# A change to a kernel

A Trainium2 kernel in raw Bass. Each change is traced through the code before it is run; then its result is given, and at the end why.

## The inputs

From the reference program:

~~~python
D_MODEL = 2048
BATCH = 1
SEQ = 256
DEPTH = 1
D_MIX = D_MODEL
D_CONV = D_MIX // 2
CONV_HEADS = 16
D_POOL = D_MIX - D_CONV
POOL_WINDOWS = (2, 4, 8, 16)
N_POOL_GROUPS = len(POOL_WINDOWS)
POOL_GROUP_DIM = D_POOL // N_POOL_GROUPS
CONV_WIDTH = 3
D_IN_PROJ = 3 * D_CONV + D_POOL
D_FF = 4 * D_MODEL
EPS = 1e-6
kernel_name = "hybrid_shortconv_pool_sqrelu_trunk"
_drawn_inputs = setup_inputs
def setup_inputs(seed: int = 0) -> dict:
    key = jax.random.key(seed)
    ks = jax.random.split(key, 12)
    f32 = jnp.float32
    x = jax.random.normal(ks[0], (BATCH, SEQ, D_MODEL), f32)
    w_in = jax.random.normal(ks[1], (DEPTH, D_MODEL, D_IN_PROJ), f32) * D_MODEL ** -0.5
    conv_w = jax.random.normal(ks[2], (DEPTH, CONV_WIDTH, D_CONV), f32) * CONV_WIDTH ** -0.5
    pool_w = jax.random.normal(ks[3], (DEPTH, N_POOL_GROUPS, POOL_GROUP_DIM, POOL_GROUP_DIM), f32) * POOL_GROUP_DIM ** -0.5
    pool_scale = 1.0 + 0.1 * jax.random.normal(ks[4], (DEPTH, D_POOL), f32)
    w_out = jax.random.normal(ks[5], (DEPTH, D_MIX, D_MODEL), f32) * D_MIX ** -0.5
    norm_mix = 1.0 + 0.05 * jax.random.normal(ks[6], (DEPTH, D_MODEL), f32)
    norm_mlp = 1.0 + 0.05 * jax.random.normal(ks[7], (DEPTH, D_MODEL), f32)
    w_up = jax.random.normal(ks[8], (DEPTH, D_MODEL, D_FF), f32) * D_MODEL ** -0.5
    w_down = jax.random.normal(ks[9], (DEPTH, D_FF, D_MODEL), f32) * D_FF ** -0.5
    norm_final = 1.0 + 0.05 * jax.random.normal(ks[10], (D_MODEL,), f32)
    return {"x": x, "w_in": w_in, "conv_w": conv_w, "pool_w": pool_w, "pool_scale": pool_scale,
            "w_out": w_out, "norm_mix": norm_mix, "norm_mlp": norm_mlp, "w_up": w_up,
            "w_down": w_down, "norm_final": norm_final}
def setup_inputs(seed=0):
    import zlib
    import numpy as np
    out = dict(_drawn_inputs(seed))
    spreads = {}
    factors = {}
    for name, (base, spread) in spreads.items():
        noise = np.random.default_rng([zlib.crc32(name.encode()), seed]).standard_normal(out[name].shape)
        drawn = base * np.exp(spread * noise) if base else spread * noise
        out[name] = __import__('jax').numpy.asarray(drawn.astype(out[name].dtype))
    for name, factor in factors.items():
        out[name] = (out[name] * factor).astype(out[name].dtype)
    return out
~~~

## The kernel

This version passes the check below. Parts that the changes do not touch are left out, as marked.

~~~python
import concourse.bass as bass
from concourse import mybir
from contextlib import ExitStack
import numpy as np
D = 2048
S = 256
P = 128
D_CONV = D_POOL = D // 2
WINDOWS = (2, 4, 8, 16)
GROUP = D_POOL // len(WINDOWS)
D_FF = 4 * D
EPS = 1e-6
KT = D // P
NT = 4
BLOCK_COLS = NT * P
CHUNKS = 4
CK = KT // CHUNKS
CHUNK_W = CK * BLOCK_COLS
IN_BLOCKS = (3 * D_CONV + D_POOL) // BLOCK_COLS
OUT_BLOCKS = D // BLOCK_COLS
FIRST_OUT = IN_BLOCKS
FIRST_UP = FIRST_OUT + OUT_BLOCKS
UPS = D_FF // BLOCK_COLS
# ... lines 24 to 41 stand in the diff
POOL_AFTER = 6
PAD = max(WINDOWS) // 2
EDGE = max(WINDOWS)
G_MIX, G_MLP = 0, KT
CONV_W = 2 * KT
POOL_SCALE = CONV_W + 3 * (KT // 2)
EDGE_INV = POOL_SCALE + KT // 2
# ... lines 49 to 58 stand in the diff
    F32, F32R = mybir.dt.float32, mybir.dt.float32r
    ALU, ACT = mybir.AluOpType, mybir.ActivationFunctionType
    ctx = ExitStack()
    with ctx:
        def sb(name, shape, dt=F32):
            return ctx.enter_context(nc.sbuf_tensor(name, shape, dt))
        def sem(name):
            return ctx.enter_context(nc.semaphore(name))
        w_raw = sb("w_raw", [P, CHUNKS, CHUNK_W])
        w_hi = sb("w_hi", [P, CHUNKS, CHUNK_W], F32R)
        w_lo = sb("w_lo", [P, CHUNKS, CHUNK_W], F32R)
# ... lines 70 to 75 left out
        val = sb("val", [P, NT, S])
# ... lines 77 to 82 left out
        ps = ctx.enter_context(nc.psum_tensor("ps", [P, 2 * NT, 2 * S], F32))
# ... lines 84 to 90 left out
        sums = (mix_mem[:, 0:CHUNK_W], mix_mem[:, CHUNK_W:2 * CHUNK_W])
        quads = act_b[:, :, :].rearrange("p (g a) s -> p g (a s)", g=8)\
                              .rearrange("p g (k s) -> p g k s", k=CK)
        held = win[:, :, :, 0:S].rearrange("p a b s -> p (a b) s")
        part_0, part_1, part_2 = cross[:, :, 0:P], cross[:, :, P:S], val[:, :, 0:P]
# ... lines 96 to 99 left out
        last_scaled = val[:, :, :].rearrange("p (t a) s -> p t (a s)", t=HALVES)
# ... lines 101 to 107 left out
        x_loaded = [sem(f"x_loaded{c}") for c in range(CHUNKS)]
        piece_loaded = [sem(f"piece_loaded{k}") for k in range(KT)]
        raw_loaded = [sem(f"raw_loaded{c}") for c in range(CHUNKS)]
# ... lines 111 to 113 left out
        lo_ready = sem("lo_ready")
        chunk_used = sem("chunk_used")
        cross_ready = sem("cross_ready")
        summed = sem("summed")
# ... lines 118 to 130 left out
        spread = sem("spread")
        inv_rms_ready = sem("inv_rms_ready")
        turned = sem("turned")
        sum_base_loaded = [sem(f"sum_base_loaded{e}") for e in range(2)]
        t1_added = sem("t1_added")
        t2_added = sem("t2_added")
        t3_added = sem("t3_added")
        t4_added = sem("t4_added")
        squared = sem("squared")
        part_ready = sem("part_ready")
        quad_hi_ready = sem("quad_hi_ready")
        quad_ready = sem("quad_ready")
        folded = sem("folded")
        rows_added = sem("rows_added")
# ... lines 145 to 165 left out
        def bank_halves(parity, half):
            return ps[:, NT * parity:NT * parity + NT, half * S:(half + 1) * S]
        def turned_tile(j, i):
            at = S * (i % 2)
            return ps[:, NT * (j % 2) + 2 + i // 2, at:at + S]
        def row_banks(parity):
            return ps[:, NT * parity:NT * parity + HALVES, :]
        def quad_hi_of(g):
            return quads[:, g, :, 0:P]
        def quad_lo_of(g):
# ... lines 176 to 191 stand in the diff
            return a[:, k0:k1, 0:S]
        def lo(a, k0, k1):
            return a[:, k0:k1, S:2 * S]
# ... lines 195 to 202 left out
        def _(sp):
            def load_x(k0, k1, loaded):
                sp.dma_start(x_feat[:, k0:k1, :], x_t[:, k0:k1, :]).then_inc(loaded, 16)
            def load_chunk(n, c):
                sp.wait_ge(lo_ready, 4 * n + (c - 3))
                sp.dma_start(w_raw[:, c, :], w_stream[bass.ds(4 * n + c, 1), :, :]
                             .rearrange("a p w -> (a p) w")).then_inc(raw_loaded[c], 16)
            for k in range(KT):
                if k == 0:
                    load_x(0, 1, x_first_loaded)
                elif k == 1:
                    load_x(1, CK, x_loaded[0])
                elif k % CK == 0:
                    load_x(k, k + CK, x_loaded[k // CK])
                sp.dma_start(w_raw[:, k // CK, piece(k)], w_stream[k // CK, :, piece(k)])\
                  .then_inc(raw_loaded[k // CK] if is_last(k) else piece_loaded[k], 16)
# ... lines 219 to 224 left out
            with sp.Fori(2, FIRST_UP + LEAD) as n:
                for c in range(CHUNKS):
                    load_chunk(n, c)
            def load_up(t, c, before):
                sp.wait_ge(lo_ready, before + 1)
                sp.dma_start(w_raw[:, c % 2, :], w_stream[CHUNKS * (FIRST_UP + t) + c, :, :])\
                  .then_inc(raw_loaded[c % 2], 16)
# ... lines 232 to 259 stand in the diff
            for t in range(HALVES):
                sp.wait_ge(out_by_dve, 2 * t + 1)
                store(t, 3, last_scaled[:, t, :])
# ... lines 263 to 270 left out
        def _(pool):
            pool.memset(ones[:, :], 1.0).then_inc(consts_set, 1)
            pool.memset(win[:, :, :, 0:PAD], 0.0).then_inc(consts_set, 1)
            pool.wait_ge(x_lo_ready, KT)
# ... lines 275 to 294 stand in the diff
            def by_hi(bank, weights_hi, act, first):
                return pe.matmul(ps[:, bank, :], weights_hi, act, start=first, stop=False)
            def by_lo(bank, weights_lo, act, last):
                return pe.matmul(ps[:, bank, 0:S], weights_lo, act[:, 0:S], start=False, stop=last)
            def hi_of_chunk(src, c, t):
                for k in range(CK):
                    for nt in range(NT):
                        at = BLOCK_COLS * k + P * nt
                        by_hi(NT * (t % 2) + nt, w_hi[:, c, at:at + P], src[:, CK * c + k, :],
                              c == 0 and k == 0)
            def lo_of_chunk(src, c, t):
                for k in range(CK):
                    for nt in range(NT):
                        at = BLOCK_COLS * k + P * nt
                        mm = by_lo(NT * (t % 2) + nt, w_lo[:, c, at:at + P], src[:, CK * c + k, :],
                                   c == CHUNKS - 1 and k == CK - 1)
                return mm
            def pair(bank, weights_hi, weights_lo, act, first, last):
                if last:
                    pe.matmul(ps[:, bank, 0:S], weights_lo, act[:, 0:S], start=False, stop=False)
                mm = pe.matmul(ps[:, bank, :], weights_hi, act, start=first, stop=last)
                if not last:
                    mm = pe.matmul(ps[:, bank, 0:S], weights_lo, act[:, 0:S], start=False, stop=False)
                return mm
            def products(src, c, k, t, nts=range(NT)):
                kt = CK * c + k
                for nt in nts:
                    at = BLOCK_COLS * k + P * nt
                    mm = pair(NT * (t % 2) + nt, w_hi[:, c, at:at + P], w_lo[:, c, at:at + P],
                              src[:, kt, :], kt == 0, kt == KT - 1)
                return mm
            def gemm_block(n, src, half, acts_before=None, norm=None, norm_after=0,
                           before_pool=False, turn_after=None):
                if not (isinstance(n, int) and n < 2):
                    pe.wait_ge(summed, n - 1 if before_pool else turn(n) - 1)
                for c in range(CHUNKS):
# ... lines 331 to 333 left out
                    hi_of_chunk(src, c, half)
                    if norm is not None and c == norm_after // CK:
                        pe.wait_ge(summed, turn(n))
                        spread_norm(norm)
                    pe.wait_ge(lo_ready, 4 * n + (c + 1))
                    lo_of_chunk(src, c, half).then_inc(chunk_used, 1)
# ... lines 340 to 347 left out
            def turn_x(j):
                pe.wait_ge(summed, turn(FIRST_OUT + j) + 1)
# ... lines 350 to 357 left out
            def row_products(c, k, parity, halves=range(HALVES)):
# ... lines 359 to 362 left out
                first, last = c == 0 and k == 0, c == CHUNKS - 1 and k == CK - 1
# ... lines 364 to 369 left out
            def row_block(n, parity, acts_before, turn_after=None):
                pe.wait_ge(summed, turn(n) - 1)
                for c in range(CHUNKS):
                    pe.wait_ge(act_ready, acts_before + (c + 1))
                    pe.wait_ge(lo_ready, 4 * n + (c + 1))
                    for k in range(CK):
                        mm = row_products(c, k, parity)
                    mm.then_inc(chunk_used, 1)
                    if turn_after is not None and c == 0:
                        turn_x(turn_after)
            def pool_job(j):
                pe.wait_ge(diff_act, 2 * j + 2)
                pe.wait_ge(summed, POOL_AFTER + j - 1)
                for g in (2 * j, 2 * j + 1):
                    for dt in range(2):
                        bank = NT * (j % 2) + 2 * (g % 2) + dt
                        for kc in range(2):
                            at = S * kc + P * dt
                            mm = pair(bank, pool_hi[:, g, at:at + P], pool_lo[:, g, at:at + P],
# ... lines 389 to 391 left out
            for _ in range(WARM_UP):
                pe.matmul(ps[:, 2 * NT - 1, 0:P], ones[:, :], ones[:, :], start=True, stop=True)
            for k in range(KT):
                if is_last(k):
                    pe.wait_ge(lo_ready, k // CK + 1)
# ... lines 397 to 400 left out
                if is_last(k):
                    mm.then_inc(chunk_used, 1)
# ... lines 403 to 415 left out
            pe.wait_ge(act_ready, 4 + 3)
            gemm_block(FIRST_UP, act_a, 0, 4, turn_after=3)
# ... lines 418 to 424 stand in the diff
                for k in range(CK):
                    for nt in range(NT):
# ... lines 427 to 429 left out
                pe.wait_ge(lo_ready, g + 1)
                for k in range(CK):
                    for nt in range(NT):
                        at = BLOCK_COLS * k + P * nt
                        mm = by_lo(nt, w_lo[:, g % 4, at:at + P], act_a[:, CK * c + k, :],
                                   c == CHUNKS - 1 and k == CK - 1)
# ... lines 436 to 443 stand in the diff
                for k in range(CK):
                    pe.matmul(to, quads[:, quad, k, 0:P], weights_of(w_hi, g, k),
                              start=first and k == 0, stop=False, skip_group_check=not first)
                    pe.matmul(to, quads[:, quad, k, P:2 * P], weights_of(w_hi, g, k),
                              start=False, stop=False, skip_group_check=not first)
                pe.wait_ge(lo_ready, g + 1)
                for k in range(CK):
                    mm = pe.matmul(to, quads[:, quad, k, 0:P], weights_of(w_lo, g, k),
                                   start=False, stop=k == CK - 1, skip_group_check=not first)
                mm.then_inc(chunk_used, 1)
            for t in range(LEAD, UPS):
                d = t - LEAD
# ... lines 456 to 480 stand in the diff
                for k in range(CK):
                    for i, (at, of) in enumerate(((0, w_hi), (P, w_hi), (0, w_lo))):
                        for t in halves:
                            mm = pe.matmul(ps[:, bank + t, :], quads[:, of_half[t], k, at:at + P],
                                           weights_of(of, g, k), start=k2 == 0 and k == 0 and i == 0,
                                           stop=k2 == 1 and k == CK - 1 and i == 2)
                if done:
# ... lines 488 to 504 stand in the diff
        @block.scalar
        def _(act):
            act.dma_start(prm[:, :], params[:, :]).then_inc(params_loaded, 16)
            def split(n, c):
                act.wait_ge(raw_loaded[c], 16 * n + 16)
                if not (isinstance(n, int) and n == 0):
                    act.wait_ge(chunk_used, 4 * n + (c - 3))
                act.activation(w_hi[:, c, :], w_raw[:, c, :], ACT.Copy).then_inc(hi_ready, 1)
            def take_cross(t, parity):
                if not (isinstance(t, int) and t == 0):
                    act.wait_ge(summed, t)
                act.activation(cross[:, :, :], bank_halves(parity, 1), ACT.Copy).then_inc(cross_ready, 1)
            def take_block(n, parity):
                act.wait_ge(chunk_used, 4 * n + 4)
                take_cross(turn(n), parity)
            def section(n, before_last=None, parity=1):
                for c in range(CHUNKS - 1):
# ... lines 522 to 525 left out
                split(n, CHUNKS - 1)
            def nothing():
                pass
            def act_b_hi(values, k0):
                def go():
                    act.wait_ge(value_ready, values)
                    act.activation(hi(act_b, k0, k0 + NT), val[:, :, :], ACT.Copy)\
                       .then_inc(act_hi_ready, 1)
                return go
            def square_half(t, j, count):
                act.wait_ge(ssq_ready, count - HALVES)
                act.activation(junk(t), x[:, t, BLOCK_COLS * j:BLOCK_COLS * (j + 1)],
                               ACT.Square, accum_out=ssq[:, t, j:j + 1]).then_inc(ssq_ready, 1)
            def square_rows(j, before):
                for t in range(HALVES):
                    square_half(t, j, before + t + 1)
# ... lines 542 to 545 left out
            def take_spread(r):
                act.wait_ge(spread, r + 1)
                act.activation(inv_rms[:, :], ps[:, 0, 0:S], ACT.Copy).then_inc(inv_rms_ready, 1)
            act.wait_ge(params_loaded, 16)
            for k in range(KT):
# ... lines 551 to 556 left out
                act.wait_ge(raw_loaded[k // CK] if is_last(k) else piece_loaded[k], 16)
# ... lines 558 to 595 left out
            for c in range(CHUNKS - 1):
                split(6, c)
            take_block(5, 1)
            for j in range(POOL_JOBS):
                act.wait_ge(pool_done, j + 1)
                take_cross(POOL_AFTER + j, j)
                act.wait_ge(summed, POOL_AFTER + j + 1)
                for i in range(NT):
                    mm = act.activation(act_b[:, NT * j + i, 0:S], val[:, i, :], ACT.Copy,
                                        scale=col(POOL_SCALE + NT * j + i))
                mm.then_inc(act_hi_ready, 1)
                if j == 0:
                    split(6, CHUNKS - 1)
            section(7, act_b_hi(1, 8), 0)
            section(8, act_b_hi(2, 12), 1)
            for j in range(OUT_BLOCKS):
                n = FIRST_OUT + 1 + j
                for c in range(CHUNKS - 1):
                    split(n, c)
                act.wait_ge(summed, turn(n - 1) + 1)
                square_rows(j, HALVES * (1 + j))
                split(n, CHUNKS - 1)
# ... lines 618 to 623 left out
            def hi_of(g, raw):
                act.wait_ge(chunk_used, g - 3)
                act.activation(w_hi[:, g % 4, :], raw, ACT.Copy).then_inc(hi_ready, 1)
# ... lines 627 to 635 stand in the diff
                banks = bank_halves(1 if t == 1 else 0, 1)
                act.activation(cross[:, :, :], banks, ACT.Copy).then_inc(cross_ready, 1)
            def square_up(t):
# ... lines 639 to 715 stand in the diff
                act.wait_ge(rows_added, j + 1)
                square_rows(j, HALVES * (1 + OUT_BLOCKS + j))
# ... lines 718 to 726 left out
        def _(dve):
            def split(n, c):
                dve.wait_ge(hi_ready, 4 * n + (c + 1))
                dve.tensor_tensor(out=w_lo[:, c, :], in0=w_raw[:, c, :],
                                  in1=w_hi[:, c, :].bitcast(F32), op=ALU.subtract)\
                   .then_inc(lo_ready, 1)
            def add_halves(t, parity, crosses):
                dve.wait_ge(cross_ready, crosses)
                dve.tensor_tensor(out=val[:, :, :], in0=bank_halves(parity, 0),
                                  in1=cross[:, :, :], op=ALU.add).then_inc(summed, 1)
                dve.wait_ge(summed, t + 1)
            def section(n, before_last, parity, crosses):
                for c in range(CHUNKS - 1):
                    split(n, c)
                add_halves(turn(n - 1), parity, crosses)
                before_last()
                split(n, CHUNKS - 1)
            def add_rows(n, parity, j):
                dve.wait_ge(chunk_used, 4 * n + 4)
                dve.tensor_tensor(out=x_cols(j), in0=row_banks(parity), in1=x_cols(j), op=ALU.add)\
                   .then_inc(summed, 1)
                dve.wait_ge(summed, turn(n) + 1)
            def row_section(n, parity, j):
                for c in range(CHUNKS - 1):
                    split(n, c)
                add_rows(n - 1, parity, j)
                split(n, CHUNKS - 1)
            def by_token():
                return inv_rms[:, None, :].to_broadcast([P, NT, S])
            def times_inv_rms(count, to):
                dve.tensor_tensor(out=to, in0=val[:, :, :], in1=by_token(), op=ALU.mult)\
                   .then_inc(normed, 1)
                dve.wait_ge(normed, count)
            def lo_of_val(count, k0):
                dve.wait_ge(act_hi_ready, count)
# ... lines 762 to 764 left out
                dve.wait_ge(act_ready, count)
# ... lines 766 to 769 left out
            def sum_squares(r, t0, t1, first, count):
                dve.wait_ge(ssq_ready, count)
                dve.tensor_reduce(out=tok_sum[:, t0:t1], in_=ssq[:, t0:t1, 0:OUT_BLOCKS],
                                  axis=mybir.AxisListType.X, op=ALU.add).then_inc(ssq_summed, 1)
                dve.wait_ge(ssq_summed, first)
# ... lines 775 to 794 left out
            for k in range(KT):
# ... lines 796 to 801 left out
                dve.tensor_tensor(out=w_lo[:, k // CK, piece(k)], in0=w_raw[:, k // CK, piece(k)],
                                  in1=w_hi[:, k // CK, piece(k)].bitcast(F32), op=ALU.subtract)\
                   .then_inc(lo_ready if is_last(k) else piece_lo, 1)
# ... lines 805 to 813 left out
            def diff(g):
                vg = v[:, 2 * g:2 * g + 2, :]
                src, to = vg, 0
                n_steps = g + 1
                to = (g + 1 + n_steps - 1) % 2
                for i in range(n_steps):
# ... lines 820 to 823 left out
                    src, to = dst, 1 - to
# ... lines 825 to 831 left out
                dve.scalar_tensor_tensor(out=d[:, :, PAD + EDGE:PAD + S],
                                         in0=src[:, :, PAD + EDGE:PAD + S],
                                         scalar=1.0 / WINDOWS[g], in1=vg[:, :, PAD + EDGE:PAD + S],
                                         op0=ALU.mult, op1=ALU.subtract).then_inc(diff_ready, 1)
# ... lines 836 to 849 left out
            dve.tensor_tensor(out=pool_lo, in0=pool_raw.rearrange("p (g w) -> p g w", g=4),
                              in1=pool_hi.bitcast(F32), op=ALU.subtract).then_inc(pool_w_ready, 1)
# ... lines 852 to 876 left out
            def take_xt(j):
                uj = u[:, NT * j:NT * j + NT, 2:2 + S]
                dve.tensor_tensor(out=uj, in0=uj, in1=val[:, :, :], op=ALU.mult).then_inc(gated, 1)
                dve.wait_ge(gated, j + 1)
            def convolve(j):
                for tap in range(3):
                    for i in range(NT * j, NT * j + NT):
                        w = col(CONV_W + (KT // 2) * tap + i)
                        to = conv[:, i, PAD:PAD + S]
# ... lines 886 to 907 left out
            add_halves(turn(2), 0, 3)
# ... lines 909 to 914 left out
            for c in range(CHUNKS - 1):
                split(6, c)
            add_halves(turn(5), 1, 6)
            take_xt(1)
            for j in range(POOL_JOBS):
                add_halves(POOL_AFTER + j, j, POOL_AFTER + j + 1)
                dve.wait_ge(act_hi_ready, j + 1)
                for i in range(NT):
                    op = lo_of_scaled(act_b[:, NT * j + i, :], val[:, i, :],
# ... lines 924 to 926 left out
                if j == 0:
                    split(6, CHUNKS - 1)
# ... lines 929 to 941 left out
            def lo_of(g, raw):
                dve.wait_ge(hi_ready, g + 1)
# ... lines 944 to 950 stand in the diff
                dve.tensor_tensor(out=to[:, :, :], in0=bank_halves(1 if t == 1 else 0, 0),
                                  in1=cross[:, :, :], op=ALU.add).then_inc(summed, 1)
                dve.wait_ge(summed, turn(FIRST_UP) + t + 1)
                dve.wait_ge(inv_rms_ready, 2)
                dve.scalar_tensor_tensor(out=to[:, :, :], in0=to[:, :, :], scalar=0.0, in1=by_token(),
                                         op0=ALU.max, op1=ALU.mult).then_inc(value_ready, 1)
            def quad_lo(s, g, src):
                dve.wait_ge(quad_hi_ready, quad_count(s, g))
# ... lines 959 to 968 stand in the diff
            def made(op):
                op.then_inc(part_ready, 1)
                parts[0] += 1
                dve.wait_ge(part_ready, parts[0])
            def make_s7():
                made(dve.tensor_tensor(out=part_2, in0=held[:, :, 0:P], in1=held[:, :, P:S],
                                       op=ALU.subtract))
            for c in range(CHUNKS):
                split(FIRST_UP + 1, c)
# ... lines 978 to 1059 stand in the diff
                gj = g_row[:, None, BLOCK_COLS * j:BLOCK_COLS * (j + 1)].to_broadcast([P, HALVES, BLOCK_COLS])
                dve.tensor_tensor(out=x_cols(j), in0=x_cols(j), in1=gj, op=ALU.mult)\
                   .then_inc(x_times_g, 1)
            dve.wait_ge(x_times_g, 3)
# ... lines 1064 to 1070 stand in the diff
                dve.tensor_tensor(out=y, in0=xt, in1=g_row[:, 3 * BLOCK_COLS:D], op=ALU.mult)\
                   .then_inc(half_scaled, 1)
                sum_squares(2 + t, t, t + 1, 2 + t, HALVES * (1 + OUT_BLOCKS + 3) + t + 1)
# ... lines 1074 to 1079 left out
def blocks_of(w, order):
    w = w.reshape(CHUNKS, CK, P, -1, BLOCK_COLS)[:, :, :, order]
    return w.transpose(3, 0, 2, 1, 4).reshape(len(order) * CHUNKS, P, CHUNK_W)
def kernel(x, w_in, conv_w, pool_w, pool_scale, w_out, norm_mix, norm_mlp, w_up, w_down, norm_final):
# ... lines 1084 to 1091 left out
    stream.append(blocks_of(np.concatenate([w_out[0][D_CONV:], w_out[0][:D_CONV]]), [0, 1, 2, 3]))
    stream.append(blocks_of(w_up[0], list(range(UPS))))
    quads = w_down[0].reshape(SLICES, 2, CK, P, 2, 2, BLOCK_COLS).transpose(0, 4, 1, 5, 3, 2, 6)
    edge_inv = np.array([[1.0 / min(t + 1, w) for t in range(EDGE)] for w in WINDOWS], np.float32)
    arrays = {
# ... lines 1097 to 1099 left out
        "w_quads": np.ascontiguousarray(quads.reshape(4 * UPS, P, CHUNK_W)),
# ... lines 1101 to 1117 left out
~~~

## The check

Each version is built for the chip and then run in the instruction-level simulator with its race detector on. The run must end, and the outputs must be finite and agree with the reference within bounds. A version can fail by a data race, a semaphore race, a deadlock, NaN or inf, wrong values, a read of memory that it has not written, or a refusal by the build. The simulator fills memory that was never written with NaN and refuses most reads of bytes that still belong to an earlier tile. The race detector takes semaphore waits and drains, with what follows from them, as order. Queue order serves between TensorE's matmuls and transposes, except in the row-tile case below; on another engine it does not order a compute instruction's write after an earlier compute instruction's read, whatever the distance. It also counts as data races, when nothing orders them, two engines on one PSUM bank and 32-partition quadrant, reads included; two matmuls from different row tiles of one tiling mode into one bank and quadrant; and two Pool instructions in which different Q7 cores both read or both write the same 16 partitions, the cores being counted from each operand's start partition. A wait on an engine's compute instruction covers its earlier compute instructions. Most reads of SBUF or PSUM bytes last written under another tensor's name are refused, padding included.

## Change 1, to the kernel above

~~~diff
--- before.py
+++ after.py
@@ -24,18 +24,26 @@
 LEAD = 2
 SEVENS = UPS - LEAD
 SLICES = UPS // 2
-UP_AT = (0, 3, 6, 8)
-A11_B11, S5_T1, N3_B22, N6_T2, S7_T3, A12_B21, A22_T4 = 1, 2, 4, 5, 7, 9, 10
-STEPS = 11
 FIRST_ITEM = CHUNKS * FIRST_UP
-FIRST_SEVEN = FIRST_ITEM + CHUNKS * LEAD
-FIRST_PLAIN = FIRST_SEVEN + STEPS * SEVENS
 PLAINS = 8
 PLAIN_OF = ((0, 0, 0), (0, 0, 1), (0, 1, 0), (0, 1, 1), (1, 0, 0), (1, 1, 0), (1, 0, 1), (1, 1, 1))
-PLAIN_RAW = (2, 0, 3, 1)
-A11, S7, S5, N6, N3, A12, A22, A21 = range(8)
+PLAIN_RAW = (0, 2, 1, 3)
+PLAIN_BANK = (5, 0, 2, 6)
+def item_order():
+    order = [("up", t, c) for t in range(LEAD) for c in range(CHUNKS)]
+    for t in range(LEAD, UPS):
+        d = t - LEAD
+        order.append(("up", t, 0))
+        if d == 0:
+            order.append(("s7_t3", 0))
+        order += [("a11_b11", d), ("up", t, 1), ("n6_t2", d), ("a12_b21", d), ("up", t, 2)]
+        if d + 1 < SEVENS:
+            order.append(("s7_t3", d + 1))
+        order += [("s5_t1", d), ("up", t, 3), ("a22_t4", d), ("n3_b22", d)]
+    return order + [("plain", f) for f in range(PLAINS)]
+ITEM = {name: FIRST_ITEM + i for i, name in enumerate(item_order())}
+S7, A11, N6, S5, A12, N3, A22, A21 = range(8)
 QUADS = 7
-FOLDS = 7
 POOL_JOBS = 2
 HALVES = S // P
 IN_CROSSES = IN_BLOCKS + POOL_JOBS
@@ -49,10 +57,6 @@
 IDENT = EDGE_INV + len(WINDOWS) * EDGE
 PARAMS = IDENT + P
 WARM_UP = 12
-def up_item(t, c):
-    return FIRST_ITEM + CHUNKS * t + c if t < LEAD else FIRST_SEVEN + STEPS * (t - LEAD) + UP_AT[c]
-def term_item(d, term):
-    return FIRST_SEVEN + STEPS * d + term
 def turn(n):
     return n if isinstance(n, int) and n < POOL_AFTER else n + POOL_JOBS
 def build(nc, x_t, x_rows, w_stream, w_quads, pool_w, params, g_final, out):
@@ -176,16 +180,24 @@
             return quads[:, g, :, P:2 * P]
         def quad_count(s, g):
             if s == SLICES - 1:
-                return QUADS * s + {A11: 1, A21: 2, A12: 3, A22: 4}[g]
+                return QUADS * s + {A21: 1, A11: 2, A12: 3, A22: 4}[g]
             return QUADS * s + g + 1
+        def fold_count(d, term):
+            if term == "s7_t3":
+                return 1 if d == 0 else fold_count(d - 1, "a12_b21") + 1
+            ahead = 1 if d + 1 < SEVENS else 0
+            return 1 + 7 * d + {"a11_b11": 1, "n6_t2": 2, "a12_b21": 3, "s5_t1": 4 + ahead,
+                                "a22_t4": 5 + ahead, "n3_b22": 6 + ahead}[term]
         def up_values(t):
             return val if t % 2 else held
         def x_quad(d, t, n):
             at = BLOCK_COLS * (2 * (d % 2) + n)
             return x[:, t, at:at + BLOCK_COLS]
+        def bank_b(d):
+            return NT + 1 + d % 2
         def plain_raw(f):
             slot = PLAIN_RAW[f % 4]
-            return slot, FIRST_UP + LEAD + (SEVENS if slot == 3 else 2 * SEVENS) + f // 4
+            return slot, FIRST_UP + LEAD + (SEVENS if slot == 2 else 2 * SEVENS) + f // 4
         def x_cols(j):
             return x[:, :, BLOCK_COLS * j:BLOCK_COLS * (j + 1)]
         def hi(a, k0, k1):
@@ -232,28 +244,32 @@
             def load_quad(to, d, n, before, loaded):
                 sp.wait_ge(lo_ready, before + 1)
                 sp.dma_start(to, w_quads[4 * d + n, :, :]).then_inc(loaded, 16)
+            def load_sum_base(d):
+                before = ITEM["up", 1, 0] if d < 2 else ITEM["a22_t4", d - 2]
+                load_quad(sums[d % 2], d, 1, before, sum_base_loaded[d % 2])
             sp.wait_ge(value_ready, 2)
+            load_sum_base(0)
             for t in range(LEAD, UPS):
                 d = t - LEAD
                 lead = d == 0
-                load_quad(sums[d % 2], d, 1, up_item(1, 0) if d < 2 else term_item(d - 2, A22_T4),
-                          sum_base_loaded[d % 2])
-                load_up(t, 0, up_item(1, 0) if lead else up_item(t - 1, 2))
-                load_quad(w_raw[:, 3, :], d, 3, up_item(1, 3) if lead else term_item(d - 1, S7_T3),
+                load_up(t, 0, ITEM["up", t - 1, 0 if lead else 2])
+                load_quad(w_raw[:, 2, :], d, 0, ITEM["up", 1, 2] if lead else ITEM["s5_t1", d - 1],
+                          raw_loaded[2])
+                load_up(t, 1, ITEM["up", t - 1, 1 if lead else 3])
+                if d + 1 < SEVENS:
+                    load_sum_base(d + 1)
+                load_quad(w_raw[:, 3, :], d, 2, ITEM["up", 1, 3] if lead else ITEM["n3_b22", d - 1],
                           raw_loaded[3])
-                load_up(t, 1, up_item(1, 1) if lead else up_item(t - 1, 3))
-                load_quad(w_raw[:, 2, :], d, 0, up_item(1, 2) if lead else term_item(d - 1, A12_B21),
-                          raw_loaded[2])
-                load_up(t, 2, up_item(t, 0))
-                load_quad(w_raw[:, 2, :], d, 2, term_item(d, A11_B11), raw_loaded[2])
-                load_up(t, 3, up_item(t, 1))
-            before = (term_item(SEVENS - 1, A12_B21), up_item(UPS - 1, 2),
-                      term_item(SEVENS - 1, S7_T3), up_item(UPS - 1, 3))
+                load_up(t, 2, ITEM["up", t, 0])
+                load_up(t, 3, ITEM["up", t, 1])
+                load_quad(w_raw[:, 3, :], d, 3, ITEM["a12_b21", d], raw_loaded[3])
+            before = (ITEM["up", UPS - 1, 2], ITEM["s5_t1", SEVENS - 1],
+                      ITEM["up", UPS - 1, 3], ITEM["n3_b22", SEVENS - 1])
             for f in range(PLAINS):
                 slot, _ = plain_raw(f)
                 d, k, n = PLAIN_OF[f]
                 load_quad(w_raw[:, slot, :], SEVENS + d, 2 * k + n,
-                          before[f] if f < 4 else FIRST_PLAIN + f - 4, raw_loaded[slot])
+                          before[f] if f < 4 else ITEM["plain", f - 4], raw_loaded[slot])
             def store(t, j, piece_of_out):
                 sp.dma_start(out[:, t, BLOCK_COLS * j:BLOCK_COLS * (j + 1)], piece_of_out)\
                   .then_inc(out_stored, 16)
@@ -275,20 +291,20 @@
             pool.memset(v[:, :, 0:PAD], 0.0).then_inc(v_pads_zero, 1)
             pool.wait_ge(pool_w_ready, 1)
             pool.memset(u[:, :, 0:2], 0.0).then_inc(u_pads_zero, 1)
-            def add_quad(to, d, n, after, added):
-                pool.wait_ge(lo_ready, after + 1)
+            def add_quad(to, d, n, added):
                 pool.dma_start(to, w_quads[4 * d + n, :, :], accum_op=ALU.add).then_inc(added, 16)
-            def add_to_base(d):
+            def make_t3(d):
                 pool.wait_ge(sum_base_loaded[d % 2], 16 * (d // 2 + 1))
-                pool.dma_start(sums[d % 2], w_quads[4 * d, :, :], accum_op=ALU.add).then_inc(t1_added, 16)
-            add_to_base(0)
+                add_quad(sums[d % 2], d, 3, t3_added)
+            make_t3(0)
             for d in range(SEVENS):
-                add_quad(sums[d % 2], d, 3, term_item(d, S5_T1), t2_added)
-                add_quad(w_raw[:, 3, :], d, 1, term_item(d, N3_B22), t3_added)
                 if d + 1 < SEVENS:
-                    add_to_base(d + 1)
-                add_quad(sums[d % 2], d, 2, term_item(d, N6_T2), t4_added)
-            pool.wait_ge(lo_ready, term_item(SEVENS - 2, A22_T4) + 1)
+                    make_t3(d + 1)
+                pool.wait_ge(lo_ready, ITEM["a11_b11", d] + 1)
+                add_quad(w_raw[:, 2, :], d, 1, t1_added)
+                pool.wait_ge(lo_ready, ITEM["n6_t2", d] + 1)
+                add_quad(sums[d % 2], d, 2, t4_added)
+            pool.wait_ge(lo_ready, ITEM["a22_t4", SEVENS - 2] + 1)
             pool.dma_start(g_row, g_final[0:1, :].to_broadcast([P, D])).then_inc(g_loaded, 16)
         @block.tensor
         def _(pe):
@@ -418,7 +434,7 @@
             gemm_block(FIRST_UP + 1, act_a, 1, norm=1, norm_after=4)
             pe.wait_ge(inv_rms_ready, 2)
             def up_chunk(t, c):
-                g = up_item(t, c)
+                g = ITEM["up", t, c]
                 if c == 0:
                     pe.wait_ge(summed, turn(FIRST_UP) + (1 if t == LEAD else t))
                 pe.wait_ge(hi_ready, g + 1)
@@ -436,8 +452,8 @@
                 mm.then_inc(chunk_used, 1)
             def weights_of(of, g, k):
                 return of[:, g % 4, BLOCK_COLS * k:BLOCK_COLS * (k + 1)]
-            def term(d, which, quad, bank, first):
-                g = term_item(d, which)
+            def term(which, d, quad, bank, first):
+                g = ITEM[which, d]
                 pe.wait_ge(quad_ready, quad_count(d // 2, quad))
                 pe.wait_ge(hi_ready, g + 1)
                 to = ps[:, bank, :]
@@ -456,25 +472,27 @@
                 up_chunk(t, 0)
                 if d == 0:
                     pe.wait_ge(summed, turn(FIRST_UP) + LEAD)
+                    term("s7_t3", 0, S7, bank_b(0), True)
                 else:
-                    pe.wait_ge(folded, FOLDS * d)
-                term(d, A11_B11, A11, NT, True)
-                term(d, S5_T1, S5, NT + 1, True)
+                    pe.wait_ge(folded, fold_count(d - 1, "n3_b22"))
+                term("a11_b11", d, A11, NT, True)
                 up_chunk(t, 1)
-                pe.wait_ge(folded, FOLDS * d + 2)
-                term(d, N3_B22, N3, NT + 1, False)
-                term(d, N6_T2, N6, NT, False)
+                pe.wait_ge(folded, fold_count(d, "a11_b11"))
+                term("n6_t2", d, N6, NT, False)
+                term("a12_b21", d, A12, NT + 3, True)
                 up_chunk(t, 2)
-                pe.wait_ge(folded, FOLDS * d + 4)
-                term(d, S7_T3, S7, NT, False)
+                if d + 1 < SEVENS:
+                    term("s7_t3", d + 1, S7, bank_b(d + 1), True)
+                pe.wait_ge(folded, fold_count(d, "n6_t2"))
+                term("s5_t1", d, S5, NT, False)
                 up_chunk(t, 3)
-                term(d, A12_B21, A12, NT + 2, True)
-                pe.wait_ge(folded, FOLDS * d + 5)
-                term(d, A22_T4, A22, NT, False)
+                term("a22_t4", d, A22, bank_b(d), False)
+                pe.wait_ge(folded, fold_count(d, "s5_t1"))
+                term("n3_b22", d, N3, NT, False)
             def plain(f, halves, done):
-                g = FIRST_PLAIN + f
+                g = ITEM["plain", f]
                 d, k2, n = PLAIN_OF[f]
-                bank = (6, 4, 0, 2)[2 * d + n]
+                bank = PLAIN_BANK[2 * d + n]
                 of_half = ((A11, A21), (A12, A22))[k2]
                 pe.wait_ge(hi_ready, g + 1)
                 pe.wait_ge(lo_ready, g + 1)
@@ -488,17 +506,17 @@
                     mm.then_inc(chunk_used, 1)
                 return mm
             last_slice = SLICES - 1
-            pe.wait_ge(quad_ready, quad_count(last_slice, A21))
-            pe.wait_ge(folded, FOLDS * SEVENS - 1)
+            pe.wait_ge(quad_ready, quad_count(last_slice, A11))
+            pe.wait_ge(folded, fold_count(SEVENS - 1, "a22_t4"))
             plain(0, range(HALVES), True)
-            pe.wait_ge(folded, FOLDS * SEVENS)
+            pe.wait_ge(summed, turn(FIRST_UP) + UPS)
             plain(1, range(HALVES), True)
             pe.wait_ge(quad_ready, quad_count(last_slice, A22))
             plain(2, range(HALVES), True)
             plain(3, range(HALVES), True)
-            pe.wait_ge(summed, turn(FIRST_UP) + UPS)
             plain(4, range(HALVES), True)
             plain(5, range(HALVES), True)
+            pe.wait_ge(rows_added, 1)
             for t in range(HALVES):
                 plain(6, (t,), False)
                 plain(7, (t,), False).then_inc(half_done, 1)
@@ -627,9 +645,9 @@
             def up_hi(t, c):
                 loads = FIRST_UP + LEAD + 2 * (t - LEAD) + c // 2 + 1
                 act.wait_ge(raw_loaded[c % 2], 16 * loads)
-                hi_of(up_item(t, c), w_raw[:, c % 2, :])
+                hi_of(ITEM["up", t, c], w_raw[:, c % 2, :])
             def take_up(t):
-                act.wait_ge(chunk_used, up_item(t, CHUNKS - 1) + 1)
+                act.wait_ge(chunk_used, ITEM["up", t, CHUNKS - 1] + 1)
                 if t >= 3:
                     act.wait_ge(quad_ready, quad_count((t - 3) // 2, N3))
                 act.wait_ge(summed, turn(FIRST_UP) + t)
@@ -639,77 +657,79 @@
                 act.wait_ge(value_ready, 2 + t + 1)
                 to = up_values(t)
                 act.activation(to[:, :, :], to[:, :, :], ACT.Square).then_inc(squared, 1)
-            def quad_hi(s, g, src, last_term):
-                if s:
-                    act.wait_ge(chunk_used, term_item(2 * s - 1, last_term) + 1)
+            def quad_hi(s, g, src, used_by=None):
+                if s and used_by:
+                    act.wait_ge(chunk_used, ITEM[used_by, 2 * s - 1] + 1)
                 act.activation(quad_hi_of(g), src, ACT.Copy).then_inc(quad_hi_ready, 1)
             for c in range(CHUNKS):
                 split(FIRST_UP + 1, c)
             take_up(0)
             take_spread(1)
             square_up(0)
+            act.wait_ge(part_ready, 1)
+            quad_hi(0, S7, part_2)
             act.wait_ge(squared, 1)
-            quad_hi(0, A11, held[:, :, 0:P], None)
-            act.wait_ge(part_ready, 1)
-            quad_hi(0, S7, part_2, None)
+            quad_hi(0, A11, held[:, :, 0:P])
             parts = 1
             for t in range(LEAD, UPS):
                 d, s = t - LEAD, (t - LEAD) // 2
                 folding = d % 2 == 0
                 up_hi(t, 0)
                 take_up(t - 1)
-                act.wait_ge(raw_loaded[2], 16 * (FIRST_UP + LEAD + 2 * d + 1))
-                hi_of(term_item(d, A11_B11), w_raw[:, 2, :])
+                if d == 0:
+                    act.wait_ge(t3_added, 16)
+                    hi_of(ITEM["s7_t3", 0], sums[0])
+                act.wait_ge(raw_loaded[2], 16 * (FIRST_UP + LEAD + d + 1))
+                hi_of(ITEM["a11_b11", d], w_raw[:, 2, :])
                 square_up(t - 1)
-                act.wait_ge(t1_added, 16 * (d + 1))
-                hi_of(term_item(d, S5_T1), sums[d % 2])
-                if folding:
-                    act.wait_ge(part_ready, parts + 1)
-                    quad_hi(s, S5, part_0, S5_T1)
                 up_hi(t, 1)
                 if folding:
                     act.wait_ge(part_ready, parts + 2)
-                    quad_hi(s, N6, part_1, N6_T2)
-                act.wait_ge(raw_loaded[3], 16 * (FIRST_UP + LEAD + d + 1))
-                hi_of(term_item(d, N3_B22), w_raw[:, 3, :])
+                    quad_hi(s, N6, part_1, "n6_t2")
+                    quad_hi(s, S5, part_0, "s5_t1")
+                elif s + 1 < SLICES - 1:
+                    act.wait_ge(part_ready, parts + 1)
+                    quad_hi(s + 1, S7, part_2, "s7_t3")
+                else:
+                    act.wait_ge(squared, t)
+                    quad_hi(s + 1, A21, held[:, :, P:S])
+                act.wait_ge(t2_added, d + 1)
+                hi_of(ITEM["n6_t2", d], sums[d % 2])
+                if folding:
+                    act.wait_ge(squared, t)
+                    quad_hi(s, A12, val[:, :, 0:P], "a12_b21")
+                act.wait_ge(raw_loaded[3], 16 * (FIRST_UP + LEAD + 2 * d + 1))
+                hi_of(ITEM["a12_b21", d], w_raw[:, 3, :])
                 if folding:
                     act.wait_ge(part_ready, parts + 3)
-                    quad_hi(s, N3, part_0, N3_B22)
-                    parts += 3
-                act.wait_ge(t2_added, 16 * (d + 1))
-                hi_of(term_item(d, N6_T2), sums[d % 2])
-                if folding:
-                    act.wait_ge(squared, t)
-                    quad_hi(s, A12, val[:, :, 0:P], A12_B21)
-                    quad_hi(s, A22, val[:, :, P:S], A22_T4)
+                    quad_hi(s, N3, part_1, "n3_b22")
+                    quad_hi(s, A22, val[:, :, P:S], "a22_t4")
                 else:
                     act.wait_ge(squared, t)
-                    quad_hi(s + 1, A11, held[:, :, 0:P], A11_B11)
+                    quad_hi(s + 1, A11, held[:, :, 0:P], "a11_b11")
+                parts += 3 if folding else 1
                 up_hi(t, 2)
-                act.wait_ge(t3_added, 16 * (d + 1))
-                hi_of(term_item(d, S7_T3), w_raw[:, 3, :])
+                if d + 1 < SEVENS:
+                    act.wait_ge(t3_added, 16 * (d + 2))
+                    hi_of(ITEM["s7_t3", d + 1], sums[(d + 1) % 2])
+                act.wait_ge(t1_added, 16 * (d + 1))
+                hi_of(ITEM["s5_t1", d], w_raw[:, 2, :])
                 up_hi(t, 3)
-                act.wait_ge(raw_loaded[2], 16 * (FIRST_UP + LEAD + 2 * d + 2))
-                hi_of(term_item(d, A12_B21), w_raw[:, 2, :])
                 act.wait_ge(t4_added, 16 * (d + 1))
-                hi_of(term_item(d, A22_T4), sums[d % 2])
-                if not folding and s + 1 < SLICES - 1:
-                    act.wait_ge(part_ready, parts + 1)
-                    quad_hi(s + 1, S7, part_2, S7_T3)
-                    parts += 1
-                elif not folding:
-                    quad_hi(s + 1, A21, held[:, :, P:S], A22_T4)
+                hi_of(ITEM["a22_t4", d], sums[d % 2])
+                act.wait_ge(raw_loaded[3], 16 * (FIRST_UP + LEAD + 2 * d + 2))
+                hi_of(ITEM["n3_b22", d], w_raw[:, 3, :])
             def plain_hi(f):
                 slot, loads = plain_raw(f)
                 act.wait_ge(raw_loaded[slot], 16 * (loads + 1))
-                hi_of(FIRST_PLAIN + f, w_raw[:, slot, :])
+                hi_of(ITEM["plain", f], w_raw[:, slot, :])
             plain_hi(0)
             take_up(UPS - 1)
             plain_hi(1)
             square_up(UPS - 1)
             act.wait_ge(squared, UPS)
-            quad_hi(SLICES - 1, A12, val[:, :, 0:P], A12_B21)
-            quad_hi(SLICES - 1, A22, val[:, :, P:S], A22_T4)
+            quad_hi(SLICES - 1, A12, val[:, :, 0:P], "a12_b21")
+            quad_hi(SLICES - 1, A22, val[:, :, P:S], "a22_t4")
             for f in range(2, PLAINS):
                 plain_hi(f)
             for j in range(3):
@@ -944,7 +964,7 @@
                 dve.tensor_tensor(out=w_lo[:, g % 4, :], in0=raw, in1=w_hi[:, g % 4, :].bitcast(F32),
                                   op=ALU.subtract).then_inc(lo_ready, 1)
             def up_lo(t, c):
-                lo_of(up_item(t, c), w_raw[:, c % 2, :])
+                lo_of(ITEM["up", t, c], w_raw[:, c % 2, :])
             def add_up(t):
                 to = up_values(t)
                 dve.wait_ge(cross_ready, IN_CROSSES + t + 1)
@@ -959,10 +979,11 @@
                 dve.tensor_tensor(out=quad_lo_of(g), in0=src, in1=quad_hi_of(g).bitcast(F32),
                                   op=ALU.subtract).then_inc(quad_ready, 1)
                 dve.wait_ge(quad_ready, quad_count(s, g))
-            def fold(d, i, term, bank, t, n, op):
-                dve.wait_ge(chunk_used, term_item(d, term) + 1)
-                if FOLDS * d + i > 1:
-                    dve.wait_ge(folded, FOLDS * d + i - 1)
+            def fold(term, d, bank, t, n, op):
+                dve.wait_ge(chunk_used, ITEM[term, d] + 1)
+                count = fold_count(d, term)
+                if count > 1:
+                    dve.wait_ge(folded, count - 1)
                 to = x_quad(d, t, n)
                 dve.tensor_tensor(out=to, in0=to, in1=ps[:, bank, :], op=op).then_inc(folded, 1)
             parts = [0]
@@ -978,82 +999,94 @@
             add_up(0)
             dve.wait_ge(squared, 1)
             make_s7()
+            quad_lo(0, S7, part_2)
             quad_lo(0, A11, held[:, :, 0:P])
             for t in range(LEAD, UPS):
                 d, s = t - LEAD, (t - LEAD) // 2
                 folding = d % 2 == 0
                 if d:
-                    fold(d - 1, 5, S7_T3, NT, 1, 1, ALU.subtract)
-                if folding:
-                    quad_lo(s, S7, part_2)
+                    fold("s5_t1", d - 1, NT, 1, 1, ALU.subtract)
                 up_lo(t, 0)
                 add_up(t - 1)
-                lo_of(term_item(d, A11_B11), w_raw[:, 2, :])
+                if d == 0:
+                    lo_of(ITEM["s7_t3", 0], sums[0])
+                dve.wait_ge(lo_ready, ITEM["s7_t3", d] + 1)
+                dve.wait_ge(raw_loaded[2], 16 * (FIRST_UP + LEAD + d + 1))
+                dve.tensor_tensor(out=sums[d % 2], in0=sums[d % 2], in1=w_raw[:, 2, :], op=ALU.add)\
+                   .then_inc(t2_added, 1)
+                lo_of(ITEM["a11_b11", d], w_raw[:, 2, :])
                 dve.wait_ge(squared, t)
                 if folding:
                     made(dve.tensor_tensor(out=part_0, in0=val[:, :, P:S], in1=held[:, :, P:S],
                                            op=ALU.subtract))
-                if d:
-                    fold(d - 1, 6, A12_B21, NT + 2, 0, 0, ALU.add)
-                lo_of(term_item(d, S5_T1), sums[d % 2])
-                if folding:
-                    quad_lo(s, S5, part_0)
                     made(dve.scalar_tensor_tensor(out=part_1, in0=held[:, :, 0:P], scalar=-1.0,
                                                   in1=part_0, op0=ALU.mult, op1=ALU.subtract))
+                elif s + 1 < SLICES - 1:
+                    make_s7()
                 if d:
-                    fold(d - 1, 7, A22_T4, NT, 1, 0, ALU.add)
+                    fold("a22_t4", d - 1, bank_b(d - 1), 1, 0, ALU.add)
                 up_lo(t, 1)
+                if d:
+                    fold("n3_b22", d - 1, NT, 0, 1, ALU.subtract)
                 if folding:
                     quad_lo(s, N6, part_1)
-                    made(dve.scalar_tensor_tensor(out=part_0, in0=part_1, scalar=-1.0,
+                    quad_lo(s, S5, part_0)
+                    made(dve.scalar_tensor_tensor(out=part_1, in0=part_1, scalar=-1.0,
                                                   in1=val[:, :, 0:P], op0=ALU.mult, op1=ALU.subtract))
                 elif s + 1 < SLICES - 1:
-                    make_s7()
-                lo_of(term_item(d, N3_B22), w_raw[:, 3, :])
-                if folding:
-                    quad_lo(s, N3, part_0)
-                fold(d, 1, A11_B11, NT, 0, 0, ALU.add)
-                lo_of(term_item(d, N6_T2), sums[d % 2])
+                    quad_lo(s + 1, S7, part_2)
+                else:
+                    quad_lo(s + 1, A21, held[:, :, P:S])
+                dve.wait_ge(t2_added, d + 1)
+                lo_of(ITEM["n6_t2", d], sums[d % 2])
                 if folding:
                     quad_lo(s, A12, val[:, :, 0:P])
+                lo_of(ITEM["a12_b21", d], w_raw[:, 3, :])
+                if d == 0:
+                    fold("s7_t3", 0, bank_b(0), 1, 1, ALU.subtract)
+                fold("a11_b11", d, NT, 0, 0, ALU.add)
+                if folding:
+                    quad_lo(s, N3, part_1)
                     quad_lo(s, A22, val[:, :, P:S])
                 else:
                     quad_lo(s + 1, A11, held[:, :, 0:P])
-                fold(d, 2, S5_T1, NT + 1, 1, 1, ALU.subtract)
                 up_lo(t, 2)
-                lo_of(term_item(d, S7_T3), w_raw[:, 3, :])
-                fold(d, 3, N3_B22, NT + 1, 0, 1, ALU.subtract)
+                if d + 1 < SEVENS:
+                    lo_of(ITEM["s7_t3", d + 1], sums[(d + 1) % 2])
+                fold("n6_t2", d, NT, 1, 0, ALU.add)
+                lo_of(ITEM["s5_t1", d], w_raw[:, 2, :])
+                fold("a12_b21", d, NT + 3, 0, 0, ALU.add)
                 up_lo(t, 3)
-                fold(d, 4, N6_T2, NT, 0, 1, ALU.subtract)
-                lo_of(term_item(d, A12_B21), w_raw[:, 2, :])
-                lo_of(term_item(d, A22_T4), sums[d % 2])
+                lo_of(ITEM["a22_t4", d], sums[d % 2])
+                if d + 1 < SEVENS:
+                    fold("s7_t3", d + 1, bank_b(d + 1), 1, 1, ALU.subtract)
+                lo_of(ITEM["n3_b22", d], w_raw[:, 3, :])
             def plain_lo(f):
-                lo_of(FIRST_PLAIN + f, w_raw[:, plain_raw(f)[0], :])
+                lo_of(ITEM["plain", f], w_raw[:, plain_raw(f)[0], :])
             def add_rows_of(j, f, bank):
-                dve.wait_ge(chunk_used, FIRST_PLAIN + f + 1)
+                dve.wait_ge(chunk_used, ITEM["plain", f] + 1)
                 dve.tensor_tensor(out=x_cols(j), in0=ps[:, bank:bank + HALVES, :], in1=x_cols(j),
                                   op=ALU.add).then_inc(rows_added, 1)
             last_slice = SLICES - 1
-            fold(SEVENS - 1, 5, S7_T3, NT, 1, 1, ALU.subtract)
-            quad_lo(last_slice, A21, held[:, :, P:S])
+            fold("s5_t1", SEVENS - 1, NT, 1, 1, ALU.subtract)
             plain_lo(0)
             add_up(UPS - 1)
             plain_lo(1)
-            fold(SEVENS - 1, 6, A12_B21, NT + 2, 0, 0, ALU.add)
+            fold("a22_t4", SEVENS - 1, bank_b(SEVENS - 1), 1, 0, ALU.add)
             dve.wait_ge(squared, UPS)
             quad_lo(last_slice, A12, val[:, :, 0:P])
             quad_lo(last_slice, A22, val[:, :, P:S])
             plain_lo(2)
-            fold(SEVENS - 1, 7, A22_T4, NT, 1, 0, ALU.add)
+            fold("n3_b22", SEVENS - 1, NT, 0, 1, ALU.subtract)
             plain_lo(3)
             plain_lo(4)
             plain_lo(5)
-            dve.wait_ge(folded, FOLDS * SEVENS)
-            add_rows_of(0, 2, 6)
+            dve.wait_ge(folded, fold_count(SEVENS - 1, "n3_b22"))
+            add_rows_of(0, 2, PLAIN_BANK[0])
             plain_lo(6)
-            add_rows_of(1, 3, 4)
+            add_rows_of(1, 3, PLAIN_BANK[1])
             plain_lo(7)
-            add_rows_of(2, 5, 0)
+            add_rows_of(2, 5, PLAIN_BANK[2])
             dve.wait_ge(g_loaded, 16)
             for j in range(3):
                 dve.wait_ge(ssq_ready, HALVES * (1 + OUT_BLOCKS + j + 1))
@@ -1064,7 +1097,7 @@
             for t in range(HALVES):
                 xt = x[:, t, 3 * BLOCK_COLS:D]
                 dve.wait_ge(half_done, t + 1)
-                dve.tensor_tensor(out=xt, in0=ps[:, 2 + t, :], in1=xt, op=ALU.add)\
+                dve.tensor_tensor(out=xt, in0=ps[:, PLAIN_BANK[3] + t, :], in1=xt, op=ALU.add)\
                    .then_inc(half_updated, 1)
                 dve.wait_ge(half_updated, t + 1)
                 y = last_scaled[:, t, :]
~~~

### Trace

1. Hunks in order.
- Constants: `item_order()`/`ITEM` replace the item arithmetic; `PLAIN_RAW`, `PLAIN_BANK` and the quad slot numbers change.
- Helpers: `quad_count` for the last slice, new `fold_count`, `bank_b` (banks 5/6), `plain_raw`.
- SP: `load_sum_base` runs one d ahead; slot 2 takes one quad per d, slot 3 two.
- Pool: `make_t3` on `t3_added`, then T1 into `w_raw` slot 2 on `t1_added`, T4 into `sums` on `t4_added`.
- PE: new term order on banks 4, 5/6, 7; plain banks (5, 0, 2, 6).
- ACT: new item and quad order, `quad_hi(..., used_by)`.
- DVE: T2 becomes a DVE add with `t2_added` += 1; folds move; N3 is built in `part_1`.

2. Is the item order the same on all engines? With UPS 16 and SEVENS 14, d=0 has 12 items, d=1..12 have 11, d=13 has 10, so the total is again 11*14. PE, ACT and DVE all run up0, (s7 at d=0), a11, up1, n6, a12, up2, s7 of d+1, s5, up3, a22, n3. `hi_of` waits `chunk_used >= g - 3`, which frees slot g%4. The orders agree.

3. Is the algebra kept? `w_quads` index 4d+n gives B11, B12, B21, B22 for n=0..3. T3 = B12+B22, T2 = T3+B11 (`sums` plus `w_raw[:, 2, :]`), T1 = B11+B12, T4 = T2+B21. Bank 4 holds P11, then +N6·T2 (folded into C21 with add), then +S5·T1 (C22 subtract), then +N3·B22 (C12 subtract). `bank_b` holds S7·T3 (C22 subtract), then +A22·T4 (C21 add). For C21, B11 gives A11-(A11+A22-A21)+A22 = A21, B12 and B22 cancel, B21 gives A22. C22 and C12 match the old sums. Values hold.

4. Fold counts. DVE runs s7(0)=1, a11=2, n6=3, a12=4, s7(1)=5, then s5=6, a22=7, n3=8, and a11(1)=9. The last d gives a12=95, s5=96, a22=97, n3=98. These equal `fold_count`.

5. Can PE overwrite a bank before its fold? n6 waits for fold a11, s5 for fold n6, n3 for fold s5, and a11 for fold n3 of d-1. s7(d+1) starts `bank_b(d-1)`, whose a22 fold is count 7, below the count 8 already waited. a22(d) accumulates after s7(d) was folded, since fold n6(d) has a larger count. Bank 7 is covered the same way. `start` clears only its own bank. Closed.

6. Quads. DVE order S7, A11, N6, S5, A12, N3, A22 gives counts 1..7; slice 7 gives A21=50, A11=51. ACT has the same order. `part_ready` is 1 at the start, 3 for N6/S5, 4 for N3, 5 for the next S7. N3 overwrites `part_1` after `quad_lo(s, N6, part_1)`, which waited for `quad_hi`. `take_up(2)` rewrites `cross` without the N3 wait, but its `chunk_used` wait for up(2,3) follows a `lo_ready` later than that `quad_lo`. Closed.

7. Raw slots. Slot 2 reloads after `s5_t1` of d-1, count `FIRST_UP + LEAD + d + 1`. Slot 3 reloads after n3(d-1) and a12(d), counts 2d+1 and 2d+2. The T1 accumulate waits for the lo of a11, which follows the T2 add that reads slot 2. The T4 accumulate waits for the lo of n6. `sums` reloads after a22 of d-2. No missing data wait here.

8. Deadlock? At d=1, a11 needs fold n3(0), which DVE runs after `up_lo(t, 1)`; the hi for that needs only item a22(0) used. n3(0) needs fold s5(0), first in DVE's next trip. SP's wait for n3(d-1) needs B22 of d-1, issued one trip earlier. No cycle appears.

9. Which increments can meet each DMA wait? For `t1_added` and `t4_added`, the issue for d+1 waits on a `lo_ready` item later than the consumer of d. For `t3_added`, ACT waits `act.wait_ge(t3_added, 16)` before the hi of s7(0), reading `sums[0]`. Pool runs `make_t3(0)`, then at d=0 at once `make_t3(1)`, which waits only `sum_base_loaded[1] >= 16`. Is that base load ordered after the first accumulate completes?

10. SP issues `load_sum_base(0)`, `load_up(2, 0)` after lo of up(1,0), slot 2 after lo of up(1,2), `load_up(2, 1)` after lo of up(1,1), then `load_sum_base(1)` with before = `ITEM["up", 1, 0]`. All are lead-block items, and none depends on `t3_added`. Pool has no `lo_ready` wait between its two `make_t3` calls. So both accumulating DMAs can be in flight, each adding 16 to `t3_added`.

11. Does anything else separate them? The Trainium skill's DMA page says that a DMA's increments come from up to 16 engines finishing independently, and that two DMAs in flight on one semaphore can satisfy a wait before the first has landed. Being on one Pool queue is not completion order. Hence `t3_added >= 16` can be met partly by `make_t3(1)`, and ACT may read an unfinished `sums[0]`. In the old code, `add_to_base(1)` stood behind Pool's wait for the lo of S5_T1 at d=0, whose hi had waited `t1_added` 16; the removed `after` wait carried that order.

12. Later trips? `make_t3(2)` needs base 2, which waits for the lo of a22(0), after s7(1) with its `t3_added` 32 wait. That closes for d+1 >= 2; only the first pair is exposed.

13. Plains. Banks 5-6 wait for fold a22(13), banks 0-1 for `summed` UPS, 2-3 likewise, and 6-7 for `rows_added` 1. `PLAIN_RAW` (0, 2, 1, 3) matches the `before` tuple and counts. Closed.

14. The algebra, banks and ring close. The one fault is the shared `t3_added` between the first two accumulates, which nothing orders on any schedule. The race detector should report it as a wait that different increments can meet. The resulting early read of `sums[0]` is the same fault seen as data, and ranks behind. The forecast is a semaphore race.

Verdict before the run: it fails with a semaphore race (chance of passing: 8 in 100).

### Result

The version failed with a semaphore race.

~~~text
SemaphoreRace: Activation (I-6154) waits for semaphore $155 t3_added >= 16, which can be met by Pool (I-395) (incremented it to 16) and also by Pool (I-397) (incremented it to 32): on hardware the wait may pass after either.
~~~

## Trying a fix

Steps 9 to 11 found it. Pool I-395 is `make_t3(0)` and I-397 `make_t3(1)`; Activation I-6154 is the `t3_added` >= 16 wait before `hi_of(ITEM["s7_t3", 0], sums[0])`. The second increment can be made to follow the first one's completion, by letting Pool wait for it; the printed `t1_added`, `t4_added` and load counts are already ordered.

~~~diff
--- before.py
+++ after.py
@@ -300,4 +300,5 @@
             for d in range(SEVENS):
                 if d + 1 < SEVENS:
+                    pool.wait_ge(t3_added, 16 * (d + 1))
                     make_t3(d + 1)
                 pool.wait_ge(lo_ready, ITEM["a11_b11", d] + 1)
~~~

Each T3 accumulate is now issued only after the previous one has added its full 16, so its increments come after those that Activation's wait counts, and after the new Pool wait too. The awaited DMA is already issued and depends on nothing later, so no cycle arises. Counts and memory stay the same. The remaining risk is a second fault hidden behind the first, in left-out lines or in the reordered folds, quads and banks, whose printed orders agree. Chance of passing: 88 in 100.

The patched version passed the check.

The run confirms that the wait before `make_t3(d + 1)` removes the reported race and that the rest passes in the simulator; the patched version was not run on a chip. It cures the fault: the first accumulate completes before the second is issued. It gives up the overlap of those two. From d = 1 on, the base load already supplies the order, so the wait adds none there. The printed code shows no other place to mend.

## Why change 1 failed

The deciding rule is that an increment is safe when it is ordered after the wait, or after the increments which that wait counted. The Trainium skill's DMA page gives the reason it matters: up to 16 engines finish independently, so two in-flight DMAs that share a semaphore can fill a count before the first has landed. By that page a chip could read an unfinished T3 sum and give wrong values.

The trace in hindsight. The forecast of a semaphore race was right. Steps 9 to 11 decided it and hold. Recounted, step 12 holds too: base 2 is gated by the lo of a22(0), which follows the hi of s7(1) and its wait for 32. Steps 2 and 4 also recount: 12 + 12 * 11 + 10 = 154 items, and a last fold count of 98. The patched version adds only one Pool wait per pass, on `t3_added`, and passed, so no second fault showed in the folds, quads, raw slots or wait order of steps 3 to 8 and 13, as far as the simulator goes.

To carry over. When DMAs are prefetched one trip ahead, check for each semaphore they share that the later DMA's issue is ordered after the wait on the earlier one, or after the earlier one's completion, above all in the first trips, where the reuse gate of the ring does not yet apply.
